# Attention heads: grouping the probability transposes of two neighbouring heads in the background generators

A Trainium2 kernel in Tile, reviewed for correctness before it was run.

## The reference

~~~python
import jax, jax.numpy as jnp
from jax import lax
import numpy as np
D_MODEL = 2048
BATCH = 1
SEQ = 256
DEPTH = 2
NORM_EPS = 1e-6
MIX_WIDTH = D_MODEL
CONV_CH = MIX_WIDTH // 2
CONV_K = 3
GLA_HEADS = 4
GLA_DV = (MIX_WIDTH // 2) // GLA_HEADS
GLA_DK = GLA_DV // 2
GLA_GATE_RANK = 16
GLA_GATE_TEMP = 16.0
GLA_CHUNK = 64
ATTN_HEADS = 16
ATTN_HEAD_DIM = D_MODEL // ATTN_HEADS
DILATED_GROUPS = ((128, 1), (512, 4), (2048, 16))
ATTN_BLOCK = 128
D_FF = 4 * D_MODEL
N_EVEN = (DEPTH + 1) // 2
N_ODD = DEPTH // 2
IN_SIZES = (CONV_CH, CONV_CH, CONV_CH, GLA_HEADS * GLA_DK, GLA_HEADS * GLA_DK,
            GLA_HEADS * GLA_DV, GLA_HEADS * GLA_DV, GLA_GATE_RANK)
IN_OFFSETS = tuple(int(v) for v in np.cumsum(IN_SIZES)[:-1])
IN_COLS = sum(IN_SIZES)
kernel_name = "hybrid_conv_gla_dilated_trunk"
def rmsnorm(x, g):
    xf = x.astype(jnp.float32)
    xf = xf * lax.rsqrt(jnp.mean(xf * xf, axis=-1, keepdims=True) + NORM_EPS)
    return (xf * g.astype(jnp.float32)).astype(x.dtype)
def causal_short_conv(u, w):
    return lax.conv_general_dilated(
        u, w[:, None, :], window_strides=(1,), padding=[(CONV_K - 1, 0)],
        dimension_numbers=('NWC', 'WIO', 'NWC'), feature_group_count=u.shape[-1])
def gla_chunked(q, k, v, log_a):
    b, t, h, dk = q.shape
    dv = v.shape[-1]
    n = t // GLA_CHUNK
    def chunks(a):
        return a.astype(jnp.float32).reshape(b, n, GLA_CHUNK, h, a.shape[-1]).transpose(1, 0, 3, 2, 4)
    qc, kc, vc = chunks(q), chunks(k), chunks(v)
    gc = jnp.cumsum(chunks(log_a), axis=3)
    causal = jnp.tril(jnp.ones((GLA_CHUNK, GLA_CHUNK), dtype=bool))
    def step(state, inp):
        qi, ki, vi, gi = inp
        o_inter = jnp.einsum('bhck,bhkv->bhcv', qi * jnp.exp(gi), state)
        rel = gi[:, :, :, None, :] - gi[:, :, None, :, :]
        decay = jnp.exp(jnp.where(causal[:, :, None], rel, -jnp.inf))
        scores = jnp.einsum('bhik,bhijk,bhjk->bhij', qi, decay, ki)
        o_intra = jnp.einsum('bhij,bhjv->bhiv', scores, vi)
        g_last = gi[:, :, -1]
        k_dec = ki * jnp.exp(g_last[:, :, None] - gi)
        state = jnp.exp(g_last)[..., None] * state + jnp.einsum('bhjk,bhjv->bhkv', k_dec, vi)
        return state, o_inter + o_intra
    s0 = jnp.zeros((b, h, dk, dv), jnp.float32)
    _, o = lax.scan(step, s0, (qc, kc, vc, gc))
    return o.transpose(1, 0, 3, 2, 4).reshape(b, t, h, dv).astype(q.dtype)
def conv_gla_mixer(h, w_in, conv_w, w_gate2, b_gate, gla_norm_g, w_out):
    b, t, _ = h.shape
    a_b, a_c, a_x, q, k, v, r, g_low = jnp.split(h @ w_in, IN_OFFSETS, axis=-1)
    y_conv = a_b * causal_short_conv(a_c * a_x, conv_w)
    q = q.reshape(b, t, GLA_HEADS, GLA_DK) * (GLA_DK ** -0.5)
    k = k.reshape(b, t, GLA_HEADS, GLA_DK)
    v = v.reshape(b, t, GLA_HEADS, GLA_DV)
    log_a = jax.nn.log_sigmoid((g_low @ w_gate2 + b_gate).astype(jnp.float32)) / GLA_GATE_TEMP
    o = gla_chunked(q, k, v, log_a.reshape(b, t, GLA_HEADS, GLA_DK))
    o = rmsnorm(o, gla_norm_g) * jax.nn.silu(r.reshape(b, t, GLA_HEADS, GLA_DV))
    y = jnp.concatenate([y_conv, o.reshape(b, t, GLA_HEADS * GLA_DV)], axis=-1)
    return y @ w_out
def dilated_branch(q, k, v, slopes, window, dilation):
    b, t, h, dh = q.shape
    steps = window // dilation
    assert steps <= ATTN_BLOCK
    span = dilation * ATTN_BLOCK
    tp = -(-t // span) * span
    n_sub = tp // dilation
    nb = n_sub // ATTN_BLOCK
    def blocks(a):
        a = jnp.pad(a, ((0, 0), (0, tp - t), (0, 0), (0, 0)))
        a = a.reshape(b, n_sub, dilation, h, dh).transpose(0, 2, 3, 1, 4)
        return a.reshape(b, dilation, h, nb, ATTN_BLOCK, dh)
    def with_prev(a):
        prev = jnp.pad(a, ((0, 0), (0, 0), (0, 0), (1, 0), (0, 0), (0, 0)))[:, :, :, :-1]
        return jnp.concatenate([prev, a], axis=4)
    qb = blocks(q)
    kw, vw = with_prev(blocks(k)), with_prev(blocks(v))
    s = jnp.einsum('brhnqc,brhnkc->brhnqk', qb, kw).astype(jnp.float32) * (dh ** -0.5)
    qi = jnp.arange(ATTN_BLOCK)[:, None]
    ki = jnp.arange(2 * ATTN_BLOCK)[None, :]
    diff = ATTN_BLOCK + qi - ki
    band = (diff >= 0) & (diff <= steps)
    after_start = (jnp.arange(nb)[:, None, None] > 0) | (ki[None] >= ATTN_BLOCK)
    mask = band[None] & after_start
    alibi = -slopes[:, None, None] * (dilation * diff).astype(jnp.float32)[None]
    s = jnp.where(mask[None, None, None], s + alibi[None, None, :, None], -jnp.inf)
    m = jnp.max(s, axis=-1, keepdims=True)
    p = jnp.exp(s - m)
    z = jnp.sum(p, axis=-1, keepdims=True)
    o = jnp.einsum('brhnqk,brhnkc->brhnqc', p, vw.astype(jnp.float32)) / z
    lse = (m + jnp.log(z))[..., 0]
    o = o.reshape(b, dilation, h, n_sub, dh).transpose(0, 3, 1, 2, 4).reshape(b, tp, h, dh)[:, :t]
    lse = lse.reshape(b, dilation, h, n_sub).transpose(0, 3, 1, 2).reshape(b, tp, h)[:, :t]
    return o, lse
def dilated_attention(h, w_qkv, w_o):
    b, t, _ = h.shape
    qkv = (h @ w_qkv).reshape(b, t, 3, ATTN_HEADS, ATTN_HEAD_DIM)
    q, k, v = qkv[:, :, 0], qkv[:, :, 1], qkv[:, :, 2]
    slopes = jnp.exp2(-8.0 * jnp.arange(1, ATTN_HEADS + 1, dtype=jnp.float32) / ATTN_HEADS)
    outs, lses = zip(*[dilated_branch(q, k, v, slopes, win, dil) for win, dil in DILATED_GROUPS])
    wts = jax.nn.softmax(jnp.stack(lses), axis=0)
    o = jnp.sum(wts[..., None] * jnp.stack(outs), axis=0)
    return o.reshape(b, t, D_MODEL).astype(h.dtype) @ w_o
def squared_relu_mlp(h, w1, w2):
    return jnp.square(jax.nn.relu(h @ w1)) @ w2
def setup_inputs(seed: int = 0) -> dict:
    key = jax.random.key(seed)
    ks = jax.random.split(key, 14)
    nrm = jax.random.normal
    f32 = jnp.float32
    return {
        'x': nrm(ks[0], (BATCH, SEQ, D_MODEL), f32),
        'norm_mix_g': 1.0 + 0.01 * nrm(ks[1], (DEPTH, D_MODEL), f32),
        'norm_mlp_g': 1.0 + 0.01 * nrm(ks[2], (DEPTH, D_MODEL), f32),
        'final_norm_g': 1.0 + 0.01 * nrm(ks[3], (D_MODEL,), f32),
        'hyb_w_in': nrm(ks[4], (N_EVEN, D_MODEL, IN_COLS), f32) * D_MODEL ** -0.5,
        'conv_w': nrm(ks[5], (N_EVEN, CONV_K, CONV_CH), f32) * CONV_K ** -0.5,
        'gla_w_gate2': nrm(ks[6], (N_EVEN, GLA_GATE_RANK, GLA_HEADS * GLA_DK), f32) * GLA_GATE_RANK ** -0.5,
        'gla_b_gate': 0.01 * nrm(ks[7], (N_EVEN, GLA_HEADS * GLA_DK), f32),
        'gla_norm_g': 1.0 + 0.01 * nrm(ks[8], (N_EVEN, GLA_DV), f32),
        'hyb_w_out': nrm(ks[9], (N_EVEN, MIX_WIDTH, D_MODEL), f32) * MIX_WIDTH ** -0.5,
        'attn_w_qkv': nrm(ks[10], (N_ODD, D_MODEL, 3 * D_MODEL), f32) * D_MODEL ** -0.5,
        'attn_w_o': nrm(ks[11], (N_ODD, D_MODEL, D_MODEL), f32) * D_MODEL ** -0.5,
        'mlp_w1': nrm(ks[12], (DEPTH, D_MODEL, D_FF), f32) * D_MODEL ** -0.5,
        'mlp_w2': nrm(ks[13], (DEPTH, D_FF, D_MODEL), f32) * D_FF ** -0.5,
    }
def reference(x, norm_mix_g, norm_mlp_g, final_norm_g, hyb_w_in, conv_w, gla_w_gate2,
              gla_b_gate, gla_norm_g, hyb_w_out, attn_w_qkv, attn_w_o, mlp_w1, mlp_w2):
    for layer in range(DEPTH):
        h = rmsnorm(x, norm_mix_g[layer])
        if layer % 2 == 0:
            e = layer // 2
            mix = conv_gla_mixer(h, hyb_w_in[e], conv_w[e], gla_w_gate2[e], gla_b_gate[e],
                                 gla_norm_g[e], hyb_w_out[e])
        else:
            o = layer // 2
            mix = dilated_attention(h, attn_w_qkv[o], attn_w_o[o])
        x = x + mix
        x = x + squared_relu_mlp(rmsnorm(x, norm_mlp_g[layer]), mlp_w1[layer], mlp_w2[layer])
    return rmsnorm(x, final_norm_g)
_first_inputs = setup_inputs
def setup_inputs(seed=0):
    import zlib
    import numpy as np
    out = dict(_first_inputs(seed))
    spreads = {}
    factors = {'norm_mix_g': 4.007,
     'norm_mlp_g': 5.315,
     'final_norm_g': 5.878,
     'gla_b_gate': 8.0,
     'gla_norm_g': 8.0}
    for name, (base, spread) in spreads.items():
        noise = np.random.default_rng([zlib.crc32(name.encode()), seed]).standard_normal(out[name].shape)
        drawn = base * np.exp(spread * noise) if base else spread * noise
        out[name] = __import__('jax').numpy.asarray(drawn.astype(out[name].dtype))
    for name, factor in factors.items():
        out[name] = (out[name] * factor).astype(out[name].dtype)
    return out
_narrow_inputs = setup_inputs
def setup_inputs(seed=0):
    out = dict(_narrow_inputs(seed))
    wider = {'norm_mlp_g': 6.67, 'final_norm_g': 6.63, 'gla_b_gate': 9.14, 'gla_norm_g': 12.0}
    for name, times in wider.items():
        mean = out[name].mean()
        out[name] = (mean + times * (out[name] - mean)).astype(out[name].dtype)
    return out
_drawn_inputs = setup_inputs
def setup_inputs(seed=0):
    import zlib
    import numpy as np
    out = dict(_drawn_inputs(seed))
    spreads = {}
    factors = {}
    for name, (base, spread) in spreads.items():
        noise = np.random.default_rng([zlib.crc32(name.encode()), seed]).standard_normal(out[name].shape)
        drawn = base * np.exp(spread * noise) if base else spread * noise
        out[name] = __import__('jax').numpy.asarray(drawn.astype(out[name].dtype))
    for name, factor in factors.items():
        out[name] = (out[name] * factor).astype(out[name].dtype)
    return out
~~~

## The kernel before

This version passed the check below.

~~~python
import math
from collections import deque
from contextlib import ExitStack
import numpy as np
import concourse.bass as bass
import concourse.tile as tile
from concourse import mybir
from concourse._compat import with_exitstack
F32 = mybir.dt.float32
F32R = mybir.dt.float32r
U8 = mybir.dt.uint8
AF = mybir.ActivationFunctionType
OP = mybir.AluOpType
AX = mybir.AxisListType
P = 128
T = 256
D = 2048
NK = D // P
HEADS = 16
DH = 128
GH = 4
DK = 128
DV = 256
CONV = 1024
DFF = 8192
NCHUNK = 4
EPS = 1e-6
C_MIX0, C_MLP0, C_MIX1, C_MLP1, C_FIN = 0, 16, 32, 48, 64
C_CONV = 80
C_GLA = 104
N_VEC = 106
class Group:
    def __init__(self, src, first, n, kind, rhs, evac, korder=None):
        self.src, self.first, self.n, self.kind = src, first, n, kind
        self.rhs, self.evac, self.korder = rhs, evac, korder
        self.ps = {}
@with_exitstack
def trunk_kernel(ctx: ExitStack, tc, xin, vecs, w_in, w_gate, w_gate2, w_out, w_qkv, w_o, w1, w2, w2f,
                 cmat, dlmat, masks, out):
    nc = tc.nc
    pe, dve, act, pool = nc.tensor, nc.vector, nc.scalar, nc.gpsimd
    PSUM = bass.MemoryType.PSUM
    small = ctx.enter_context(tc.tile_pool(name="small", bufs=1))
    const = ctx.enter_context(tc.tile_pool(name="const", bufs=1))
    wts = ctx.enter_context(tc.tile_pool(name="wts", bufs=1))
    tmp = ctx.enter_context(tc.tile_pool(name="tmp", bufs=2))
    psum = ctx.enter_context(tc.tile_pool(name="psum", bufs=8, space=PSUM))
    ctx.enter_context(tc.manual_schedule())
    RAW, WB, LA, WARM = 4, 5, 4, 5
    def bank(name):
        return psum.tile([P, 512], F32, tag="ps", name=name)
    vec = small.tile([P, N_VEC], F32, name="vec")
    cm = small.tile([P, 2, P], F32, name="cm")
    ident, cums = cm[:, 0, :], cm[:, 1, :]
    ones = small.tile([P, 1], F32, name="ones")
    small.tile([P, 88], F32, name="fill")
    x = const.tile([P, NK, T], F32, name="x")
    gpool = tc.alloc_tile_pool(name="gla", bufs=1)
    msk = gpool.tile([P, 8, P], U8, name="msk")
    wg2 = gpool.tile([64, 512], F32, name="wg2")
    ap_, gl = {}, {"ended": 0}
    def end_gla():
        while bg:
            advance()
        gpool.release()
        ap_["p"] = ctx.enter_context(tc.tile_pool(name="att", bufs=2, reuse_waits="tile"))
        ap_["p"].tile([P, 16], F32, bufs=1, name="fill3")
        ap_["pT"] = [ap_["p"].tile([P, 2, 512], F32R, bufs=1, name=f"pT{i}") for i in range(2)]
        for t in ap_["pT"]:
            pool.memset(t[:, :, 384:].bitcast(F32), 0.0)
        ap_["dl"] = ap_["p"].tile([P, 2, 384], F32, bufs=1, name="dl")
        act.dma_start(ap_["dl"], dlmat)
    act.dma_start(vec, vecs)
    dve.memset(ones, 1.0)
    act.activation(tmp.tile([P, 8], F32, tag="rv", name="first")[:, :1], ones, AF.Copy)
    busy = tmp.tile([P, T], F32, tag="sqp", bufs=1, name="busy")
    pool.memset(busy, 0.0)
    pool.memset(wg2[:32, :], 0.0)
    wg3 = [const.tile([P, 4, P], F32R, tag=f"ys{4 + i}", name=f"wg3{i}") for i in range(4)]
    for t in wg3:
        pool.memset(t.bitcast(F32), 0.0)
    p = bank("warm")
    for _ in range(WARM):
        pe.matmul(p[:, :T], lhsT=busy[:, :P], rhs=busy, start=True, stop=True)
    steps = []
    def add(g):
        for i in range(g.n):
            steps.append((g, i))
    raws, his, los = {}, {}, {}
    def parts(s):
        return (slice(0, 512), slice(512, 1024)) if s == 0 else (slice(0, 1024),)
    def load(s):
        g, i = steps[s]
        if g.kind == "h":
            raws[s] = wts.tile([P, 1024], F32, tag="raw", bufs=RAW, name=f"raw{s}")
            nc.sync.dma_start(raws[s][:, :256], g.src)
            return
        raws[s] = wts.tile([P, 1024], F32, tag="raw", bufs=RAW, name=f"raw{s}")
        for c in parts(s):
            nc.sync.dma_start(raws[s][:, c], g.src[g.first + i, :, c])
    def place(s):
        return slice(0, 1024) if steps[s][0].kind == "b" else slice(16, 1040)
    def split_high(s):
        if steps[s][0].kind == "h":
            r = raws[s][:, :256].rearrange("p (k c) -> p k c", c=16)
            for q in range(4):
                act.activation(wg3[q][:, :, :16], r[:, 4 * q:4 * q + 4, :], AF.Copy)
            his[s] = None
            return
        his[s] = wts.tile([P, 1088], F32R, tag="wh", bufs=WB, name=f"wh{s}")[:, place(s)]
        for c in parts(s):
            act.activation(his[s][:, c], raws[s][:, c], AF.Copy)
    def split_low(s):
        r = raws.pop(s)
        if steps[s][0].kind == "h":
            r = r[:, :256].rearrange("p (k c) -> p k c", c=16)
            for q in range(4):
                dve.tensor_tensor(wg3[q][:, :, 32:48], r[:, 4 * q:4 * q + 4, :],
                                  wg3[q][:, :, :16].bitcast(F32), op=OP.subtract)
            los[s] = None
            return
        los[s] = wts.tile([P, 1088], F32R, tag="wl", bufs=WB, name=f"wl{s}")[:, place(s)]
        for c in parts(s):
            dve.tensor_tensor(los[s][:, c], r[:, c], his[s][:, c].bitcast(F32), op=OP.subtract)
    def mm(out_, lhsT, rhs, start, stop):
        pe.matmul(out_, lhsT=lhsT, rhs=rhs, start=start, stop=stop, skip_group_check=True)
    def three(p, wh, wl, rhs, start, stop):
        hi, lo = rhs[:, :T], rhs[:, T:]
        mm(p, wh, hi, start, False)
        mm(p, wh, lo, False, False)
        mm(p, wl, hi, False, stop)
    def part_of(g, j):
        return g.ps[j // 2][:, (j % 2) * T:(j % 2 + 1) * T]
    def sub_a(g, i, j, wh, wl):
        if j // 2 not in g.ps:
            g.ps[j // 2] = bank(f"acc{j // 2}")
        p = part_of(g, j)
        for kk in range(2):
            n = 2 * i + kk
            c = slice(kk * 512 + j * P, kk * 512 + (j + 1) * P)
            three(p, wh[:, c], wl[:, c], g.rhs(n), n == 0 and j % 2 == 0, n == 15)
    def sub_b(g, i, j, wh, wl):
        tt, kk = divmod(j, 2)
        if tt not in g.ps:
            g.ps[tt] = bank(f"accv{tt}")
        p = g.ps[tt]
        n = 2 * i + kk
        a = g.rhs(n)
        hi, lo = a[:, tt * P:(tt + 1) * P], a[:, T + tt * P:T + (tt + 1) * P]
        c = slice(kk * 512, (kk + 1) * 512)
        mm(p, hi, wh[:, c], n == 0, False)
        mm(p, lo, wh[:, c], False, False)
        mm(p, hi, wl[:, c], False, n == 15)
    def sub_g(g, i, j, wh, wl):
        if 0 not in g.ps:
            g.ps[0] = bank("accg")
        p = g.ps[0]
        for kk in range(2 * j, 2 * j + 2):
            n = 8 * i + kk
            c = slice(kk * P, (kk + 1) * P)
            three(p[:, :T], wh[:, c], wl[:, c], g.rhs(n), n == 0, n == 15)
    def sub_h(g, i, j, wh, wl):
        if 0 not in g.ps:
            g.ps[0] = bank("accg")
        for n in range(4 * j, 4 * j + 4):
            mm(g.ps[0], wg3[n // 4][:, n % 4, :], g.rhs(n), n == 0, n == 15)
    bg = []
    clock = [0]
    def advance():
        clock[0] += 1
        for item in list(bg):
            if item[1] <= clock[0]:
                wait = next(item[0], None)
                if wait is None:
                    bg.remove(item)
                else:
                    item[1] = clock[0] + max(wait, 1)
                if wait != 0:
                    return
    def spawn(gen, after=1):
        bg.append([gen, clock[0] + after])
    xs = {}
    def scale_split(k, col):
        t = const.tile([P, 2 * T], F32R, tag=f"xs{k}", name=f"xs{k}")
        g_ = vec[:, col + k:col + k + 1]
        act.activation(t[:, :T], x[:, k, :], AF.Copy, scale=g_)
        dve.scalar_tensor_tensor(t[:, T:], x[:, k, :], g_, t[:, :T].bitcast(F32),
                                 op0=OP.mult, op1=OP.subtract)
        xs[k] = t
    ssq = {}
    def square_sum(k):
        if k == 0:
            ssq["a"] = const.tile([P, T], F32, tag="ssq", bufs=2, name="ssq")
            act.activation(ssq["a"], x[:, k, :], AF.Square)
            ssq["all"] = [ssq["a"]]
        else:
            sq = tmp.tile([P, T], F32, tag="sq", name="sq")
            act.activation(sq, x[:, k, :], AF.Square)
            dve.tensor_tensor(ssq["a"], ssq["a"], sq, op=OP.add)
    R = {}
    def rsqrt_cols(dst, src, scale, n):
        v = tmp.tile([P, 8], F32, tag="rv", name="rv")[:, :n]
        a = tmp.tile([P, 8], F32, tag="ra", name="ra")[:, :n]
        dve.tensor_scalar(v, src, scale, EPS, op0=OP.mult, op1=OP.add)
        act.activation(a, v, AF.Sqrt)
        dve.reciprocal(dst, a)
        dve.tensor_tensor(a, dst, dst, op=OP.mult)
        dve.tensor_tensor(a, a, v, op=OP.mult)
        dve.tensor_scalar(a, a, -0.5, 1.5, op0=OP.mult, op1=OP.add)
        dve.tensor_tensor(dst, dst, a, op=OP.mult)
    def norm_factor(last=False):
        p = bank("pss")
        for a in ssq["all"]:
            for tt in range(2):
                mm(p[:, tt:tt + 1], a[:, tt * P:(tt + 1) * P], ones, a is ssq["all"][0] and tt == 0,
                   a is ssq["all"][-1])
        if last:
            idle = bank("idle")
            for _ in range(5):
                pe.matmul(idle[:, :P], lhsT=ident, rhs=ident, start=True, stop=True)
        yield 1
        c = R["c"] = small.tile([P, 2], F32, tag="rc", bufs=2, name="rc")
        rsqrt_cols(c, p[:, :2], 1.0 / D, 2)
        yield 7
        p = bank("prb")
        for tt in range(2):
            pe.matmul(p[:, tt * P:(tt + 1) * P], lhsT=c[:, tt:tt + 1].to_broadcast([P, P]),
                      rhs=ident, start=True, stop=True)
        R["ps"] = p
        if last:
            return
        yield 1
        b = R["b"] = const.tile([P, T], F32, tag="rb", bufs=2, name="rb")
        act.activation(b, p[:, :T], AF.Copy)
        b2 = R["b2"] = const.tile([P, T], F32, tag="rb2", bufs=2, name="rb2")
        dve.tensor_tensor(b2, b, b, op=OP.mult)
        yield 1
    def grab(p, tag="u", bufs=4):
        u = tmp.tile([P, T], F32, tag=tag, bufs=bufs, name=tag)
        act.activation(u, p, AF.Copy)
        return u
    def split_into(t, v):
        act.activation(t[:, :T], v, AF.Copy)
        dve.tensor_tensor(t[:, T:], v, t[:, :T].bitcast(F32), op=OP.subtract)
    later = deque()
    def flush():
        while later:
            later.popleft()()
    def residual(k, p, col=None, last=False, mlp=False):
        if mlp:
            t = tmp.tile([P, T], F32, tag="t", bufs=3, name="t")
            dve.tensor_tensor(t, p, R["b2"], op=OP.mult)
            p = t
        dve.tensor_tensor(x[:, k, :], x[:, k, :], p, op=OP.add)
        if col is not None:
            def rest():
                if last:
                    if k % 2 == 0:
                        xf[k // 2] = const.tile([P, 2, T], F32, tag=f"xs{k // 2}", name=f"xf{k // 2}")
                    if k == NK - 1:
                        sq = tmp.tile([P, T], F32, tag="sq", name="sq")
                        act.activation(sq, x[:, k, :], AF.Square)
                        ssq["all"].append(sq)
                    else:
                        square_sum(k)
                    act.activation(xf[k // 2][:, k % 2, :], x[:, k, :], AF.Copy,
                                   scale=vec[:, col + k:col + k + 1])
                else:
                    scale_split(k, col)
                    square_sum(k)
                if k == NK - 1 and not last:
                    spawn(norm_factor(), 15)
            later.append(rest)
    ys = {}
    def y_tile(k):
        ys[k] = const.tile([P, 2 * T], F32R, tag=f"ys{k}", name=f"ys{k}")
        return ys[k]
    def evac_qk(pair):
        def f(j, p):
            if j == 0:
                gl["q", pair] = gpool.tile([P, 2, T], F32, tag="gq", bufs=2, name="gq")
                gl["k", pair] = gpool.tile([P, 2, T], F32, tag="gk", bufs=2, name="gk")
            u = grab(p) if pair == 0 else p
            def rest():
                if j < 2:
                    dve.scalar_tensor_tensor(gl["q", pair][:, j, :], u, DK ** -0.5, R["b"],
                                             op0=OP.mult, op1=OP.mult)
                else:
                    dve.tensor_tensor(gl["k", pair][:, j - 2, :], u, R["b"], op=OP.mult)
            if pair == 0:
                spawn(after_norm(rest))
            else:
                rest()
        return f
    def after_norm(f):
        while "b" not in R:
            yield 0
        f()
        yield 1
    def evac_v(store, i):
        def f(tt, p):
            if tt == 0:
                store[i] = gpool.tile([P, 2, 512], F32, tag="v", bufs=2, name="v")
            act.activation(store[i][:, tt, :], p, AF.Copy, scale=R["c"][:, tt:tt + 1])
        return f
    def evac_glow(j, p):
        t = tmp.tile([P, T], F32, tag="sqp", bufs=1, name="gt")
        act.activation(t[:64, :], p[:64, :T], AF.Copy)
        dve.tensor_tensor(t[:16, :], t[:16, :], p[:16, T:], op=OP.add)
        ga = gl["ga"] = gpool.tile([64, T], F32, tag="ga", bufs=1, name="ga")
        dve.memset(ga, 1.0)
        def rest():
            dve.tensor_tensor(ga[:16, :], t[:16, :], R["b"][:16, :], op=OP.mult)
            dve.tensor_tensor(ga[32:48, :], t[32:48, :], R["b"][32:48, :], op=OP.mult)
            spawn(gates(), 12)
        spawn(after_norm(rest), 2)
    def gates():
        la = gl["la"] = gpool.tile([P, 2, 512], F32, tag="la", bufs=1, name="la")
        ps = [bank("pz") for _ in range(2)]
        for tt in range(2):
            pe.matmul(ps[tt], lhsT=gl["ga"][:49, tt * P:(tt + 1) * P], rhs=wg2[:49, :],
                      start=True, stop=True)
        yield 3
        for tt in range(2):
            act.activation(la[:, tt, :], ps[tt], AF.Abs)
        act.activation(la, la, AF.Exp, scale=-1.0)
        act.activation(la, la, AF.Ln, bias=1.0)
        yield 1
        for tt in range(2):
            dve.scalar_tensor_tensor(la[:, tt, :], ps[tt], 0.0, la[:, tt, :], op0=OP.min,
                                     op1=OP.subtract)
        yield 9
        gl["ready"] = True
    def gla_pair(pair):
        while gl["ended"] < pair or "ready" not in gl:
            yield 0
        q, k = gl["q", pair], gl["k", pair]
        la = gl["la"]
        p = bank("pg")
        for h in range(2):
            for tt in range(2):
                c = (2 * pair + h) * P
                pe.matmul(p[:, h * T + tt * P:h * T + (tt + 1) * P], lhsT=la[:, tt, c:c + P],
                          rhs=cums, start=True, stop=True)
        yield 2
        G = gpool.tile([P, 2, T], F32, tag="G", name="G")
        act.activation(G.rearrange("p h t -> p (h t)"), p, AF.Copy)
        yield 2
        gs = gpool.tile([P, 2, 1], F32, tag="gs", name="gs")
        dve.tensor_tensor(gs, G[:, :, 63:64], G[:, :, 127:128], op=OP.add)
        AT = gpool.tile([P, 4, P], F32, tag="AT", name="AT")
        dve.memset(AT, 0.0)
        off = gpool.tile([P, 2, P], F32, tag="off", name="off")
        E, W, PS = {}, {}, {}
        def halves(t, b):
            v = t.rearrange("p h (n s b) -> p (h n) s b", s=2, b=b)
            return v[:, :, 0, :], v[:, :, 1, :]
        def expo(lv):
            b = 1 << lv
            e = E[lv] = gpool.tile([P, 2, T], F32, tag="E", bufs=2, name="E")
            if b <= 64:
                g0, g1 = halves(G, b)
                e0, e1 = halves(e, b)
                mid = g0[:, :, b - 1:b].to_broadcast([P, T // b, b])
                dve.tensor_tensor(e0, mid, g0, op=OP.subtract)
                if b < 64:
                    dve.tensor_tensor(e1, g1, mid, op=OP.subtract)
                else:
                    dve.tensor_copy(e1, g1)
        def exp(lv):
            e = E[lv]
            if lv < 7:
                act.activation(e, e, AF.Exp)
                return
            act.activation(e[:, :, 128:192], G[:, :, 128:192], AF.Exp)
            for h in range(2):
                g_, e_ = G[:, h, :], e[:, h, :]
                act.activation(e_[:, :64], g_[:, :64], AF.Exp, scale=-1.0, bias=gs[:, h, :])
                act.activation(e_[:, 64:128], g_[:, 64:128], AF.Exp, scale=-1.0,
                               bias=g_[:, 127:128])
                act.activation(e_[:, 192:], g_[:, 192:], AF.Exp, bias=g_[:, 191:192])
        def weigh(lv):
            b = 1 << lv
            w = W[lv] = gpool.tile([P, 2, T], F32, tag="W", bufs=2, name="W")
            e = E.pop(lv)
            for s, src in ((0, k), (1, q)):
                dve.tensor_tensor(halves(w, b)[s], halves(e, b)[s], halves(src, b)[s], op=OP.mult)
        def score(lv):
            p = PS[lv] = bank("psc")
            for h in range(2):
                if lv == 7:
                    w = W[lv]
                    pe.matmul(p[:, h * P:(h + 1) * P], lhsT=w[:, h, :P], rhs=w[:, h, P:],
                              start=True, stop=True)
                else:
                    for tt in range(2):
                        c = slice(tt * P, (tt + 1) * P)
                        l, r = (k, q) if lv < 0 else (W[lv], W[lv])
                        pe.matmul(p[:, (2 * h + tt) * P:(2 * h + tt + 1) * P], lhsT=l[:, h, c],
                                  rhs=r[:, h, c], start=True, stop=True)
        def merge(lv):
            p = PS.pop(lv)
            W.pop(lv, None)
            if lv == 7:
                act.activation(off.rearrange("p h t -> p (h t)"), p[:, :T], AF.Copy)
            else:
                m = msk[:, lv + 1, :].unsqueeze(1).to_broadcast([P, 4, P])
                dve.copy_predicated(AT, m, p.rearrange("p (b t) -> p b t", b=4))
        for st in range(9):
            if st < 8:
                expo(st)
                yield 2
                exp(st)
            yield 2 if st < 8 else 6
            score(st - 1)
            yield 1
            if st < 8:
                weigh(st)
            yield 2
            merge(st - 1)
            yield 1
        if pair == 0:
            r = gl["r"].rearrange("p n t -> p (n t)")
            act.activation(r, r, AF.Silu)
        yield 3
        v = gl["v"][pair]
        for h in range(2):
            po = bank("po")
            for dvt in range(2):
                c = slice(h * DV + dvt * P, h * DV + (dvt + 1) * P)
                o_ = po[:, dvt * T:(dvt + 1) * T]
                mm(o_[:, :P], v[:, 0, c], AT[:, 2 * h, :], True, True)
                mm(o_[:, P:], v[:, 0, c], off[:, h, :], True, False)
                mm(o_[:, P:], v[:, 1, c], AT[:, 2 * h + 1, :], False, True)
                yield 1
            sq = gpool.tile([P, 2, T], F32, tag="E", bufs=2, name="osq")
            act.activation(sq.rearrange("p d t -> p (d t)"), po, AF.Square)
            yield 4
            pss = bank("pos")
            for tt in range(2):
                for dvt in range(2):
                    mm(pss[:, tt:tt + 1], sq[:, dvt, tt * P:(tt + 1) * P], ones, dvt == 0,
                       dvt == 1)
            yield 1
            rc = tmp.tile([P, 2], F32, tag="orc", name="orc")
            rsqrt_cols(rc, pss[:, :2], 1.0 / DV, 2)
            yield 8
            prb = bank("porb")
            for tt in range(2):
                pe.matmul(prb[:, tt * P:(tt + 1) * P], lhsT=rc[:, tt:tt + 1].to_broadcast([P, P]),
                          rhs=ident, start=True, stop=True)
            yield 2
            rb = gpool.tile([P, T], F32, tag="orb", bufs=1, name="orb")
            act.activation(rb, prb[:, :T], AF.Copy)
            y = gpool.tile([P, 2, T], F32, tag="W", bufs=2, name="oy")
            for dvt in range(2):
                n = (2 * pair + h) * 2 + dvt
                dve.scalar_tensor_tensor(y[:, dvt, :], po[:, dvt * T:(dvt + 1) * T],
                                         vec[:, C_GLA + dvt:C_GLA + dvt + 1], rb,
                                         op0=OP.mult, op1=OP.mult)
                dve.tensor_tensor(y[:, dvt, :], y[:, dvt, :], gl["r"][:, n, :], op=OP.mult)
                split_into(y_tile(8 + n), y[:, dvt, :])
                yield 1
        gl["ended"] += 1
    def evac_r(half):
        def f(j, p):
            u = grab(p)
            n = 4 * half + j
            def rest():
                if n == 0:
                    gl["r"] = gpool.tile([P, 8, T], F32, name="r")
                pool.tensor_tensor(gl["r"][:, n, :], u, R["b"], op=OP.mult)
            later.append(rest)
        return f
    cv = {}
    def evac_conv(which, half):
        def f(j, p):
            n = 4 * half + j
            if which == "c":
                u = cv[n] = gpool.tile([P, T], F32, tag=f"cc{j}", bufs=1, name=f"cc{j}")
                act.activation(u, p, AF.Copy)
                return
            u = grab(p)
            def rest_x():
                pool.tensor_tensor(u, u, cv[n], op=OP.mult)
                pool.tensor_tensor(u, u, R["b2"], op=OP.mult)
                y = cv[n]
                w = [vec[:, C_CONV + i * 8 + n:C_CONV + i * 8 + n + 1] for i in range(3)]
                yield 3 + 2 * j
                act.activation(y, u, AF.Copy, scale=w[2])
                yield 3
                for s in (1, 2):
                    dve.scalar_tensor_tensor(y[:, s:], u[:, :T - s], w[2 - s], y[:, s:],
                                             op0=OP.mult, op1=OP.add)
            def rest_b():
                pool.tensor_tensor(u, u, R["b"], op=OP.mult)
                pool.tensor_tensor(u, u, cv[n], op=OP.mult)
                yield 4 + 2 * j
                split_into(y_tile(n), u)
            spawn(rest_x() if which == "x" else rest_b())
        return f
    at = {}
    def evac_av(i):
        def f(tt, p):
            if tt == 0:
                at["v", i] = ap_["p"].tile([P, 2112], F32R, tag="v", bufs=2, name="v")[:, 16:]
            o = [at["v", i][:, (2 * part + tt) * 512:(2 * part + tt + 1) * 512] for part in range(2)]
            c = R["c"][:, tt:tt + 1]
            act.activation(o[0], p, AF.Copy, scale=c)
            dve.scalar_tensor_tensor(o[1], p, c, o[0].bitcast(F32), op0=OP.mult, op1=OP.subtract)
        return f
    def evac_aqk(pair):
        def f(j, p):
            if j == 0:
                at["q", pair] = ap_["p"].tile([P, 1088], F32R, tag="gq", name="aq")[:, 16:]
                at["k", pair] = ap_["p"].tile([P, 1088], F32R, tag="gk", name="ak")
            t = tmp.tile([P, T], F32, tag="u", bufs=4, name="u")
            dve.tensor_tensor(t, p, R["b"], op=OP.mult)
            split_into(at["q" if j < 2 else "k", pair][:, (j % 2) * 512:(j % 2 + 1) * 512], t)
            if j == 3:
                (spawn(head(2 * pair), 10), spawn(head(2 * pair + 1), 11))
        return f
    def head(h):
        q, k = (at[n, h // 2][:, (h % 2) * 512:(h % 2 + 1) * 512] for n in "qk")
        v = at["v", h // 4]
        slope = 2.0 ** (-8.0 * (h + 1) / HEADS)
        bias = ap_["p"].tile([P, 384], F32, tag="bias", name="bias")
        dve.scalar_tensor_tensor(bias, ap_["dl"][:, 0, :], slope, ap_["dl"][:, 1, :], op0=OP.mult, op1=OP.add)
        ps = bank("pqk")
        for i, c in enumerate((P, 0)):
            o_ = ps[:, i * T:(i + 1) * T]
            qh, ql = q[:, c:c + P], q[:, T + c:T + c + P]
            mm(o_, qh, k[:, :T], i == 0, False)
            mm(o_, qh, k[:, T:2 * T], False, False)
            mm(o_, ql, k[:, :T], False, True)
        yield 1
        st = ap_["p"].tile([P, 3, P], F32, tag="st", name="st")
        sf = st.rearrange("p b t -> p (b t)")
        dve.scalar_tensor_tensor(sf, ps[:, :384], DH ** -0.5, bias, op0=OP.mult, op1=OP.add)
        nm = ap_["p"].tile([P, 3], F32, tag="nm", name="nm")
        dve.tensor_reduce(nm, st, axis=AX.X, op=OP.max, negate=True)
        dve.tensor_tensor(nm[:, 1:2], nm[:, 0:1], nm[:, 1:2], op=OP.min)
        z = ap_["p"].tile([P, 2], F32, tag="z", name="z")
        act.activation(sf[:, :T], sf[:, :T], AF.Exp, bias=nm[:, 1:2], accum_out=z[:, 0:1])
        act.activation(sf[:, T:], sf[:, T:], AF.Exp, bias=nm[:, 2:3], accum_out=z[:, 1:2])
        yield 2
        dve.reciprocal(z, z)
        dve.tensor_scalar(sf[:, :T], sf[:, :T], z[:, 0:1], None, op0=OP.mult)
        dve.tensor_scalar(sf[:, T:], sf[:, T:], z[:, 1:2], None, op0=OP.mult)
        yield 9
        pt = bank("ppt")
        for i, b in enumerate((2, 0, 1)):
            pe.transpose(pt[:, i * P:(i + 1) * P], st[:, b, :], ident)
        yield 1
        pT = ap_["pT"][h % 2]
        act.activation(pT[:, 0, :384], pt[:, :384], AF.Copy)
        dve.tensor_tensor(pT[:, 1, :384], pt[:, :384], pT[:, 0, :384].bitcast(F32), op=OP.subtract)
        yield 8
        po = bank("pao")
        for tt, o_ in enumerate((po[:, :T], po[:, P:384])):
            vh, vl = (v[:, (2 * part + tt) * 512 + (h % 4) * DH:][:, :DH] for part in range(2))
            ph, pl = (pT[:, part, tt * T:(tt + 1) * T] for part in range(2))
            mm(o_, vh, ph, tt == 0, False)
            mm(o_, vh, pl, False, False)
            mm(o_, vl, ph, False, tt == 1)
        yield 1
        y = y_tile(h)
        split_into(y, po[:, :T])
        yield 1
    hs = {}
    def evac_h(i, last=False):
        def f(j, p):
            u = tmp.tile([P, T], F32, tag="u", bufs=4, name="u")
            act.activation(u, p, AF.Relu)
            n = 4 * i + j
            def rest():
                dve.tensor_tensor(u, u, u, op=OP.mult)
                if last:
                    dve.tensor_tensor(u, u, R["b2"], op=OP.mult)
                hs[n] = const.tile([P, 2 * T], F32R, tag=f"ys{n}", name=f"hs{n}")
                split_into(hs[n], u)
            later.append(rest)
        return f
    xf = {}
    def add_mlp(layer, col, last=False):
        per = DFF // NCHUNK // 512
        for c in range(NCHUNK):
            for i in range(per):
                g = (layer * NCHUNK + c) * per + i
                add(Group(w1, g * 8, 8, "a", lambda n: xs[n], evac_h(i, last and c == NCHUNK - 1)))
            for i in range(4):
                g = (layer * NCHUNK + c) * 4 + i
                fin = c == NCHUNK - 1
                if last and fin and i == 3:
                    for j in range(4):
                        add(Group(w2f, 2 * j, 2, "g", lambda n: hs[n],
                                  lambda _, p, j=j: residual(12 + j, p, col, True)))
                    continue
                add(Group(w2, g * 8, 8, "a", lambda n: hs[n],
                          lambda j, p, i=i, fin=fin: residual(
                              4 * i + j, p, col if fin else None, last and fin, not (last and fin))))
    YORDER = [0, 1, 2, 3, 8, 9, 10, 11, 12, 13, 14, 15, 4, 5, 6, 7]
    gl["v"] = {}
    X = lambda n: xs[n]
    triggers = {}
    for pair in range(2):
        add(Group(w_in, 32 * pair, 8, "a", X, evac_qk(pair)))
        if pair == 0:
            add(Group(w_gate, 0, 1, "h", X, evac_glow))
        add(Group(w_in, 32 * pair + 8, 8, "b", X, evac_v(gl["v"], pair)))
        triggers[len(steps)] = lambda pair=pair: spawn(gla_pair(pair), 6)
        if pair == 0:
            add(Group(w_in, 16, 8, "a", X, evac_r(0)))
            add(Group(w_in, 24, 8, "a", X, evac_r(1)))
    for half in range(2):
        for i, which in enumerate("cxb"):
            add(Group(w_in, 48 + 8 * (3 * half + i), 8, "a", X, evac_conv(which, half)))
    for i in range(4):
        add(Group(w_out, 8 * i, 8, "a", lambda n: ys[YORDER[n]],
                  lambda j, p, i=i: residual(4 * i + j, p, C_MLP0)))
    triggers[len(steps) + 8 * (DFF // 512 // NCHUNK)] = end_gla
    add_mlp(0, C_MIX1)
    for quad in range(4):
        add(Group(w_qkv, 24 * quad, 8, "b", X, evac_av(quad)))
        for s in range(2):
            add(Group(w_qkv, 24 * quad + 8 + 8 * s, 8, "a", X, evac_aqk(2 * quad + s)))
    o_groups = [Group(w_o, 8 * i, 8, "a", lambda n: ys[n],
                      lambda j, p, i=i: residual(4 * i + j, p, C_MLP1)) for i in range(4)]
    steps += [(g, i) for g in o_groups[:2] for i in range(7)]
    steps += [(g, 7) for g in o_groups[:2]]
    for g in o_groups[2:]:
        add(g)
    add_mlp(1, C_FIN, last=True)
    def load_x(i):
        nc.sync.dma_start(x[:, 2 * i:2 * i + 2, :], xin[:, 2 * i:2 * i + 2, :])
    def first_scale(i):
        for k in (2 * i, 2 * i + 1):
            scale_split(k, C_MIX0)
    for i in range(RAW):
        load_x(i)
        load(i)
    for s in range(LA):
        first_scale(s)
        split_high(s)
        split_low(s)
        load_x(s + 4)
        load(s + RAW)
    act.dma_start(cm, cmat)
    act.dma_start(wg2[:16, :], w_gate2[:16, :])
    act.dma_start(wg2[32:49, :], w_gate2)
    def first_norm():
        for k in range(NK):
            square_sum(k)
            yield 2
        yield 6
        yield from norm_factor()
    spawn(first_norm(), 16)
    def load_masks():
        for i in range(2):
            m = gpool.tile([P, 2, T], F32, tag="E", bufs=2, name="mload")
            mf = m.rearrange("p h t -> p (h t)")
            nc.sync.dma_start(mf, masks[:, 512 * i:512 * (i + 1)])
            pool.tensor_copy(msk[:, 4 * i:4 * i + 4, :].rearrange("p m t -> p (m t)"), mf)
            yield 8
    spawn(load_masks(), 40)
    SUB = {"a": (sub_a, 4), "b": (sub_b, 4), "g": (sub_g, 4), "h": (sub_h, 4)}
    for s, (g, i) in enumerate(steps):
        if s in triggers:
            flush()
            triggers[s]()
        if s < 4:
            first_scale(s + 4)
        if s + LA < len(steps):
            split_high(s + LA)
        f, n = SUB[g.kind]
        wh, wl = his.pop(s), los.pop(s)
        for j in range(n):
            f(g, i, j, wh, wl)
            if j == 1:
                if s + LA < len(steps):
                    split_low(s + LA)
                if s + LA + RAW < len(steps):
                    load(s + LA + RAW)
            flush()
            if i == g.n - 1:
                if g.kind == "a" and j % 2 == 1:
                    g.evac(j - 1, part_of(g, j - 1))
                    g.evac(j, part_of(g, j))
                    del g.ps[j // 2]
                elif g.kind == "b" and j % 2 == 1:
                    g.evac(j // 2, g.ps.pop(j // 2))
                elif g.kind == "g" and j == n - 1:
                    g.evac(0, g.ps.pop(0)[:, :T])
                elif g.kind == "h" and j == n - 1:
                    g.evac(0, g.ps.pop(0))
            advance()
    flush()
    while bg:
        advance()
    for _ in norm_factor(last=True):
        pass
    cuts = [0, 1, 2, 4, 6, 8, 10, 12, 14, 16]
    for a, b in zip(cuts, cuts[1:]):
        t = xf[a // 2][:, a % 2:a % 2 + b - a, :]
        dve.tensor_tensor(t, t, R["ps"][:, :T].unsqueeze(1).to_broadcast([P, b - a, T]), op=OP.mult)
        nc.sync.dma_start(out[:, a:b, :], t)
def _blocks(w):
    n = w.shape[1] // 512
    return np.ascontiguousarray(
        w.reshape(8, 2, P, n, 512).transpose(3, 0, 2, 1, 4)).reshape(n * 8, P, 1024)
def _constants():
    i = np.arange(P)
    cm = np.zeros((P, 2, P), np.float32)
    cm[:, 0] = np.eye(P)
    cm[:, 1] = ((i[:, None] <= i[None, :]) & (i[:, None] // 64 == i[None, :] // 64)) / 16.0
    dl = np.zeros((P, 2, 3, P), np.float32)
    for b, (q0, k0) in enumerate(((P, 0), (P, P), (0, 0))):
        d = (q0 + i)[:, None] - (k0 + i)[None, :]
        n = (d >= 0) * ((d <= 128) * 1 + (d % 4 == 0) * 1 + (d % 16 == 0) * 1)
        dl[:, 0, b] = np.where(n > 0, -d, 0)
        dl[:, 1, b] = np.where(n > 0, np.log(np.maximum(n, 1)), -1e30)
    m = np.zeros((P, 8, P), np.float32)
    m[:, 0] = np.eye(P)
    for lv in range(7):
        b = 1 << lv
        same = i[:, None] // (2 * b) == i[None, :] // (2 * b)
        m[:, lv + 1] = same & ((i[:, None] // b) % 2 == 0) & ((i[None, :] // b) % 2 == 1)
    return cm, dl.reshape(P, 2, 384), m.reshape(P, 1024)
def _layout(x, norm_mix_g, norm_mlp_g, final_norm_g, hyb_w_in, conv_w, gla_w_gate2, gla_b_gate,
            gla_norm_g, hyb_w_out, attn_w_qkv, attn_w_o, mlp_w1, mlp_w2):
    f = lambda a: np.asarray(a)
    col = lambda v: f(v).reshape(-1, P).T
    a = {}
    a["xin"] = np.ascontiguousarray(f(x)[0].T.reshape(NK, P, T).transpose(1, 0, 2))
    a["vecs"] = np.ascontiguousarray(np.concatenate(
        [col(norm_mix_g[0]), col(norm_mlp_g[0]), col(norm_mix_g[1]), col(norm_mlp_g[1]),
         col(final_norm_g), col(conv_w[0][0]), col(conv_w[0][1]), col(conv_w[0][2]),
         col(gla_norm_g[0])], axis=1))
    w = f(hyb_w_in[0])
    ab, ac, ax, q, k, v, r, g = np.split(w, np.cumsum([1024] * 3 + [512] * 2 + [1024] * 2), axis=1)
    parts = []
    for pr in range(2):
        c = slice(pr * 256, pr * 256 + 256)
        parts += [q[:, c], k[:, c], v[:, pr * 512:pr * 512 + 512]] + [r] * (pr == 0)
    for h in range(2):
        c = slice(h * 512, h * 512 + 512)
        parts += [ac[:, c], ax[:, c], ab[:, c]]
    a["w_in"] = _blocks(np.concatenate(parts, axis=1))
    a["w_gate"] = np.ascontiguousarray(g.reshape(NK, P, 16).transpose(1, 0, 2)).reshape(P, 256)
    a["w_gate2"] = np.concatenate([f(gla_w_gate2[0]), f(gla_b_gate[0])[None]], axis=0)
    wo = f(hyb_w_out[0]).reshape(NK, P, D)
    a["w_out"] = _blocks(wo[[0, 1, 2, 3, 8, 9, 10, 11, 12, 13, 14, 15, 4, 5, 6, 7]].reshape(D, D))
    w = f(attn_w_qkv[0])
    parts = []
    for quad in range(4):
        parts.append(w[:, 4096 + quad * 512:4096 + quad * 512 + 512])
        for s in range(2):
            c = quad * 512 + s * 256
            parts += [w[:, c:c + 256], w[:, 2048 + c:2048 + c + 256]]
    a["w_qkv"] = _blocks(np.concatenate(parts, axis=1))
    a["w_o"] = _blocks(f(attn_w_o[0]))
    a["w1"] = np.concatenate([_blocks(f(mlp_w1[l])) for l in range(2)])
    a["w2"] = np.concatenate([_blocks(f(mlp_w2[l]).reshape(NCHUNK, D, D)[c])
                              for l in range(2) for c in range(NCHUNK)])[:-8]
    a["w2f"] = np.ascontiguousarray(
        f(mlp_w2[1])[-D:, -512:].reshape(2, 8, P, 4, P).transpose(3, 0, 2, 1, 4)).reshape(8, P, 1024)
    a["cmat"], a["dlmat"], a["masks"] = _constants()
    return a
_ORDER = ["xin", "vecs", "w_in", "w_gate", "w_gate2", "w_out", "w_qkv", "w_o", "w1", "w2", "w2f",
          "cmat", "dlmat", "masks"]
def kernel(**inputs):
    import concourse.bacc as bacc
    from concourse.bass_utils import run_bass_kernel_spmd
    nc = bacc.Bacc("TRN2", target_bir_lowering=False, num_devices=1)
    arrays = {n: np.ascontiguousarray(v) for n, v in _layout(**inputs).items()}
    aps = {n: nc.dram_tensor(n, arrays[n].shape, mybir.dt.from_np(arrays[n].dtype),
                             kind="ExternalInput").ap() for n in _ORDER}
    out = nc.dram_tensor("out_dram", (P, NK, T), F32, kind="ExternalOutput").ap()
    with tile.TileContext(nc) as tc:
        trunk_kernel(tc, **aps, out=out)
    r = run_bass_kernel_spmd(nc, [arrays], core_ids=[0])
    o = r.results[0]["out_dram"]
    return np.ascontiguousarray(o.transpose(2, 1, 0)).reshape(1, T, D)
~~~

## The change

The two heads of a pair used to transpose their normalised probabilities separately, each when its own generator reached that point. The new code lets the even head wait until its partner's probabilities are ready and then issues all six TensorE transposes back to back, into one PSUM bank per head. The odd head picks up its finished bank from the shared `at` dictionary, and both continue as before with the high/low split and the value product.

~~~diff
--- before.py
+++ after.py
@@ -547,11 +547,19 @@
         dve.reciprocal(z, z)
         dve.tensor_scalar(sf[:, :T], sf[:, :T], z[:, 0:1], None, op0=OP.mult)
         dve.tensor_scalar(sf[:, T:], sf[:, T:], z[:, 1:2], None, op0=OP.mult)
         yield 9
-        pt = bank("ppt")
-        for i, b in enumerate((2, 0, 1)):
-            pe.transpose(pt[:, i * P:(i + 1) * P], st[:, b, :], ident)
+        at["st", h] = st
+        if h % 2 == 0:
+            while ("st", h + 1) not in at:
+                yield 0
+            for n in (h, h + 1):
+                at["pt", n] = bank("ppt")
+                for i, b in enumerate((2, 0, 1)):
+                    pe.transpose(at["pt", n][:, i * P:(i + 1) * P], at["st", n][:, b, :], ident)
+        while ("pt", h) not in at:
+            yield 0
+        pt = at["pt", h]
         yield 1
         pT = ap_["pT"][h % 2]
         act.activation(pT[:, 0, :384], pt[:, :384], AF.Copy)
         dve.tensor_tensor(pT[:, 1, :384], pt[:, :384], pT[:, 0, :384].bitcast(F32), op=OP.subtract)
~~~

## The check

The check is the build for the chip, then a run in the instruction-level simulator with its race detector on. The run must end, and the outputs must be finite and agree with the reference within bounds. The ways it can end:

A. it passes
B. a data race: two accesses to the same memory (SBUF, PSUM or DRAM) that nothing orders, a PSUM bank conflict among them
C. a semaphore race: a wait that different increments can meet, or an increment or clear that is not ordered with a wait and can change what the wait sees
D. deadlock or hang: instructions wait on each other for ever, whether the build finds the cycle, the simulator stops, or the run times out
E. NaN or inf turns up in an output or on the way
F. wrong values: finite, but they differ from the reference by more than the check allows
G. a read of memory that was never written or still holds another tile's data, or an access out of bounds
H. the build refuses the kernel: no space, an operand or instruction that the hardware rules do not allow, or a check of the builder such as low-precision accumulation
I. the chip stops the program with an error

## The review, before the run

The riskiest point is the new rendezvous, since each generator now waits for the other.

**Generator progress.** Both heads of a pair are always spawned together: `(spawn(head(2 * pair), 10), spawn(head(2 * pair + 1), 11))`. A `yield 0` makes `advance` go on to the next item, so the polling even head cannot starve the odd one. The odd head publishes `at["st", h] = st` before it waits for its bank, so there is no circular wait.

Let t0 be the clock at the spawn, with at most one working item per tick:
- Even head: scores at t0+10, softmax at t0+11, normalise at t0+13, publish at t0+22, then poll.
- Odd head: scores at t0+12, softmax at t0+14, normalise at t0+16, publish at t0+25, then poll.
- At t0+26 the even head issues all six transposes. Its `pT` is written at t0+27 and the odd head's at t0+29.
- The `pao` matmuls come at t0+35 and t0+38, the `y` splits at t0+36 and t0+39, and the generators end at t0+37 and t0+40.

**`st` slots.** The tag has two buffers. Both are now held until t0+26. Groups are 8 steps of 4 subs, so the next pair is spawned no earlier than t0+32 and first writes `st` at t0+43. Three `st` tiles are never live together, and the slot wait points at transposes already issued. `bias`, `nm` and `z` also have two slots, and their users are unchanged.

**PSUM banks.** There are eight. The foreground holds two during the qkv groups and four while `o_groups[:2]` are interleaved. At t0+26 there are two `ppt` banks, and both `pqk` banks had their last read by t0+14. In the final pair, the second o group opens banks at t0+29 and t0+31. The even `ppt` was last read at t0+27 and the odd one at t0+29, and `pao` follows with at most two live. The peak is about six.

**References kept in `at`.** The banks and `st` tiles stay in the dictionary for ever. That does not pin a slot: `at["q", pair]` was already kept for eight pairs on a two-slot tag in the passing version.

**Ordering of `pt`.** PE writes it, ACT reads it into `pT[:, 0]`, and DVE reads it in the subtract that also consumes ACT's output. ACT and DVE are therefore ordered on that bank. The two heads use different banks, so ACT evacuating the first does not touch the bank of the second. Tile tracks these accesses by tile, whichever generator issues them.

**`pT`.** One tile per parity. The pair's writes at t0+27 and t0+29 are read at t0+35 and t0+38. The next write to either tile is at least 32 ticks after the previous one. The zeroed tail past column 384 is untouched.

**Late consumer.** The output projection needs `ys[14]` and `ys[15]` at the fifteenth o step, about t0+57. They are created at t0+36 and t0+39. `ys[12]` and `ys[13]` exist by t0+7 and are used from t0+25. No stale dictionary entry can be picked up.

**v, q, k lifetimes.** `v` is captured at the head's start, and its slot is rewritten two quads later. `q` and `k` are rewritten 64 or more ticks later. Both are safe.

**Values.** Block order `(2, 0, 1)`, `ident`, and shapes `[P, 3, P]` and 384 columns are unchanged. The stored `st` is published after both `tensor_scalar` normalisations. The loop variable `n` does not collide with the generator expression's own `n`, and `pt` is bound for both parities.

**PSUM flags.** Three transposes into one bank, nothing accumulated on them, exactly as before. Open accumulation groups are in other banks.

The place that deserves the least trust is the delay of the last pair against the o projection and its four open banks. It has about 17 ticks and two banks to spare.

Chances: A 94%, B 1%, C 0.5%, D 2%, E 0.3%, F 1%, G 0.7%, H 0.4%, I 0.1%.

Forecast: A.

## The result

The version passed the check.

## An earlier try

An earlier version of this change deadlocked:

~~~text
DeadlockException: Deadlock detected!
Tile u_2716 (needed by I-2717, InstActivation from kernel.py::240) is waiting for a slot of tag 'u' (without tag= or offset=, a tile's tag is its name) of pool 'tmp' (bufs=4); all of that tag's slots are held by u_2396, u_2697, u_2699, u_2714.
Tile raw81_2738 (needed by I-2739, InstDMACopy from kernel.py::100) is waiting for a slot of tag 'raw' of pool 'wts' (bufs=4); all of that tag's slots are held by raw77_2575, raw78_2615, raw79_2655, raw80_2695.
If the tiles on a line above must be live at the same time, raise bufs= for their tag or give some of them another tag.
  line 787, in kernel: with tile.TileContext(nc) as tc:
~~~

From that version to this one:

~~~diff
--- before.py
+++ after.py
@@ -435,7 +435,7 @@
                 yield 1
             sq = gpool.tile([P, 2, T], F32, tag="E", bufs=2, name="osq")
             act.activation(sq.rearrange("p d t -> p (d t)"), po, AF.Square)
-            yield 6
+            yield 4
             pss = bank("pos")
             for tt in range(2):
                 for dvt in range(2):
~~~

## Why

**What the earlier try decides.** That version already had the paired transposes and differed only in `yield 6` instead of `yield 4` after the `osq` square in `gla_pair`. It deadlocked around step 72, long before any `head` exists. The rendezvous was therefore not the cause.

**The deadlock, in code order.** Line 240 is the `act.activation(u, p, AF.Copy)` in `grab`. `load(s + LA + RAW)` fetches `raw80` in step 72 and `raw81` in step 73, so the four tiles around I-2717 come from the evacuations of step 72, the end of the first half's `b` group. The four `u` tiles before them come from step 64, the end of the `x` group. Each of those is read by a `rest_x` generator that needs three turns: the Pool products, the ACT scale and the DVE sums.

`advance` gives one working turn per tick, in spawn order, so `gla_pair(1)` goes ahead of every `rest_x`. Four subs a step put the clock at 291 when the fourth `b` tile is grabbed. Counting the yields, `gla_pair(0)` starts at tick 99.

- With 4: it ends at 218 and `gla_pair(1)` starts at 219. The `rest_x` of `j == 3` gets its turns at 274, 288 and 291. The third falls in the last `advance` before the fourth grab.
- With 6: the two passes over `h` add 4 ticks, so `gla_pair(1)` starts at 223. The first three `rest_x` finish at 268, 273 and 289. The fourth has had only its first turn, at 278, when the clock reads 291.

So the three freed slots go to `u_2697`, `u_2699` and `u_2714`, and `u_2396` is still held. In code order the waiter, I-2717, comes first. The holder's remaining ACT read comes after it on the same ACT queue, so neither moves. `raw81` only follows: the reader of `raw77`, `split_high(77)`, also stands behind I-2717 on ACT.

**Why the rendezvous holds.** With t0 the clock at the spawn, `at["st", h] = st` runs at t0+22 for the even head and t0+25 for the odd head, in each case before that head waits for the other. A poll is `yield 0`, which does not end the tick. At t0+26 all six transposes are in PE order. Publishing `st` only after the odd head had its bank would have left both polling for ever (not run).

**Slots.** `st` has two buffers. The next pair spawns at t0+32 at the earliest and first writes `st` at t0+43, after the transposes in code order. Waiting across two pairs would have made a third `st` wait for transposes that come later in code order, as the fourth `b` tile waited for a later read; whether that deadlocks depends on what stands between them on the queues (not run). References kept in `at` pin nothing, as the older `at["q", pair]` entries show.

**PSUM and values.** The DVE subtract reads `pT[:, 0, :384]`, which ACT wrote from the same bank, so the two reads of `pt` are ordered. Block order and shapes are unchanged.

**Not settled.** No run isolates the rendezvous with other delays, and nothing shown measures its speed. The tick counts come from the code; no trace is printed.

## On a chip

No chip run is shown. The Trainium skill's PSUM page says that two engines in one bank and quadrant at once raise an error; from the code, the DVE read of each `ppt` bank follows ACT's through `pT`. Whether six transposes in a row save time on the chip rests on nothing shown.

## The review in hindsight

The forecast was right. The step that decided it was the tick table: the odd head "publishes `at["st", h] = st` before it waits for its bank, so there is no circular wait", together with the third `st` write at t0+43. A count of the yields gives the same ticks.

Its least-trusted place, the o projection with "about 17 ticks and two banks to spare", is not where the schedule is tightest. The `u` tag in the convolution evacuations has no tick to spare in code order in this version: the last `rest_x` issues its final reads at tick 291, just before the fourth grab of step 72. That code is outside the printed change and was the same in the passing version, so leaving it out did not harm the verdict.

## What to carry to other kernels

In a kernel that issues background work by counted ticks, a delay is also a statement about slots: work held back past the first write that needs its slot can deadlock, as here, where the release stood behind the waiter on the same engine's queue. When any yield changes, recount the turns of that generator and of every one behind it against the next grab of each tag it holds, also in phases far from the edit. For a rendezvous between generators, check that each publishes before it waits, and that the tiles held meanwhile fit their tag's buffers until the meeting point.
